# A change to a kernel

A Trainium2 kernel in raw Bass. Each change is traced through the code before it is run; then its result is given, and at the end why.

## The inputs

From the reference program:

~~~python
D_MODEL = 1024
BATCH = 1
SEQ = 256
DEPTH = 2
HEAD_DIM = 64
MIX_WIDTH = D_MODEL
MOBA_HEADS = 6
MLSTM_HEADS = 4
SWA_Q_HEADS = 6
SWA_KV_HEADS = 2
MOBA_WIDTH = MOBA_HEADS * HEAD_DIM
MLSTM_WIDTH = MLSTM_HEADS * HEAD_DIM
SWA_Q_WIDTH = SWA_Q_HEADS * HEAD_DIM
SWA_KV_WIDTH = SWA_KV_HEADS * HEAD_DIM
MOBA_BLOCK = 256
MOBA_TOPK = 3
MOBA_Q_CHUNK = 64
MLSTM_CHUNK = 64
CONV_WIDTH = 4
SWA_WINDOW = 128
ROPE_THETA = 10000.0
D_FF = 4 * D_MODEL
NORM_EPS = 1e-6
IN_SPLITS = (MOBA_WIDTH, MOBA_WIDTH, MOBA_WIDTH, SWA_Q_WIDTH, SWA_KV_WIDTH, SWA_KV_WIDTH, 2 * MLSTM_WIDTH, MLSTM_WIDTH, MLSTM_WIDTH, MLSTM_HEADS, MLSTM_HEADS)
IN_WIDTH = sum(IN_SPLITS)
RET_HEADS = D_MODEL // 128
RET_QK_DIM = 64
RET_V_DIM = 128
RET_QK = RET_HEADS * RET_QK_DIM
RET_V = RET_HEADS * RET_V_DIM
CHUNK = 128
ROPE_BASE = 10000.0
POOL_WINDOWS = (2, 4, 8, 16)
POOL_GROUPS = len(POOL_WINDOWS)
POOL_DIM = D_MODEL // 2
POOL_GROUP_DIM = POOL_DIM // POOL_GROUPS
N_BRANCH = 2
N_MOD = 6
def setup_inputs(seed=0):
    out = dict(first_inputs(seed))
    for name, value in second_inputs(seed + 1).items():
        if name != "x":
            out[name + "_2"] = value
    return out
def setup_inputs(seed=0):
    import zlib
    import numpy as np
    out = dict(_drawn_inputs(seed))
    spreads = {}
    factors = {'conv_b': 4.173,
     'igate_b': 35.783,
     'mlstm_norm': 4.624,
     'moba_q_norm': 8.0,
     'moba_k_norm': 8.0,
     'swa_q_norm': 8.0,
     'swa_k_norm': 8.0,
     'swa_sinks': 3.728,
     'b_ada_2': 8.0,
     'norm1_2': 8.0,
     'pool_scale_2': 6.306,
     'norm2_2': 8.0,
     'final_norm_2': 8.151}
    for name, (base, spread) in spreads.items():
        noise = np.random.default_rng([zlib.crc32(name.encode()), seed]).standard_normal(out[name].shape)
        drawn = base * np.exp(spread * noise) if base else spread * noise
        out[name] = __import__('jax').numpy.asarray(drawn.astype(out[name].dtype))
    for name, factor in factors.items():
        out[name] = (out[name] * factor).astype(out[name].dtype)
    return out
~~~

## The kernel

This version passes the check below. Parts that the changes do not touch are left out, as marked.

~~~python
import math
from contextlib import ExitStack
import concourse.bass as bass
from concourse import mybir
F32 = mybir.dt.float32
F32R = mybir.dt.float32r
ACT = mybir.ActivationFunctionType
ALU = mybir.AluOpType
AX = mybir.AxisListType.X
ds = bass.ds
P = 128
D = 1024
S = 256
# ... lines 14 to 128 left out
def program(nc, consts, x, ln1, w_in, conv_w, conv_b, igate_b, fgate_b, mlstm_norm, moba_q_norm, moba_k_norm,
# ... lines 130 to 133 left out
    with ctx:
# ... lines 135 to 221 left out
            mbc = sb("mbc", [P, 4, S], F32, mix_a)
# ... lines 223 to 265 left out
        slab_used = sem("slab_used")
# ... lines 267 to 294 left out
        f_bc = sem("f_bc"); f_bcsb = sem("f_bcsb"); f_uc = sem("f_uc"); f_ucsb = sem("f_ucsb")
# ... lines 296 to 329 left out
        def _(sp):
            def load(i, dst, src):
                if i >= NS:
                    sp.wait_ge(slab_used, i - NS + 1)
# ... lines 334 to 448 left out
        def _(pool):
# ... lines 450 to 458 left out
            pool.wait_ge(slab_used, 12)
            pool.dma_start(wgrp[:], w_pool_grp_2.rearrange("l g i o -> i (l g) o")).then_inc(s_grp, 16)
            gates = a0[1] + A_AT[C_GATES]
            pool.wait_ge(slab_used, gates - NS + 1)
            nc.gpsimd.memset(raw[:, gates % NS], 0.0).then_inc(zeroed, 1)
            pool.wait_ge(slab_used, a_mlp[1] + 1)
            pool.dma_start(con[:, K_DEC:], consts[:, N_DEC:]).then_inc(s_con2, 16)
        @block.scalar
        def _(act):
# ... lines 468 to 514 left out
            for l in range(LAYERS):
# ... lines 516 to 524 left out
                def spread_max():
                    for n in range(2):
                        act.wait_ge(f_bc, l * 2 + n + 1)
                        nc.scalar.activation(flat(mbc[:, 2 * n:2 * n + 2]), mx[:, 1 + n], ACT.Copy).then_inc(f_bcsb, 1)
                def spread_exp():
                    act.wait_ge(f_uc, l + 1)
                    nc.scalar.activation(ebc[:], mx[:, 0], ACT.Exp, scale=-2.0).then_inc(f_bcsb, 1)
# ... lines 532 to 587 left out
                    if l == 0:
                        act.wait_ge(vec_ready, 2)
                    act.wait_ge(ap_ev, e0 + A_AT[C_XQK + k] + 1)
                    nc.scalar.activation(cv[:, k], proj[:, A_PLACE[C_XQK + k]], ACT.Identity, scale=vec(V_CONVW + l * 16 + 12 + k),
                                         bias=vec(V_CONVB + l * 4 + k)).then_inc(cv_first, 1)
                def weights(h):
                    act.wait_ge(ml_arg, l * 4 + h + 1)
                    nc.scalar.activation(m_w[h // 2][:, h % 2], marg[:, h % 2], ACT.Exp, scale=-1.0).then_inc(ml_w, 1)
                def exps(j):
                    p = PAIRS[j]
                    i = j % 2
                    act.wait_ge(at_nb, l * 6 + j + 1)
                    if j >= 2:
                        act.wait_ge(at_t, l * 6 + j - 1)
                    for n in range(2):
                        for t, (a, b) in enumerate(((0, P), (P, 3 * P))):
                            ins = nc.scalar.activation(pr[i][:, n, a:b], mx[:, n, a:b], ACT.Exp, bias=st_nb[:, i, n, t:t + 1],
                                                       scale=HD ** -0.5, accum_out=st_den[:, i, n, t:t + 1])
                    if p >= 3:
                        for n in range(2):
                            at = l * 6 + 2 * (p - 3) + n
                            ins = nc.scalar.activation(st_es[:, i, n], st_nb[:, i, n], ACT.Exp, bias=sink[:, at:at + 1])
                    ins.then_inc(at_e, 1)
                def turned(j):
                    act.wait_ge(at_t, l * 6 + j + 1)
                    if j >= 1:
                        act.wait_ge(at_o, l * 6 + j)
                    nc.scalar.activation(pT[:], mx[:, 2:4, 0:384], ACT.Copy).then_inc(at_pt, 1)
                def output_hi(j):
                    act.wait_ge(at_o, l * 6 + j + 1)
                    nc.scalar.activation(y_hi[:, W_ORDER[2 + j]].rearrange("p (a t) -> p a t", a=2), mx[:, 2:4, 384:512],
                                         ACT.Copy).then_inc(at_hi, 1)
                if l == 0:
                    for k in range(KT):
                        act.wait_ge(x_ready, (2, 2, 4, 6)[k // 2])
                        nc.scalar.activation(hd_hi[:, k], xT[:, k], ACT.Copy, scale=ln1_of(0)(k)).then_inc(n_hi, 1)
                        if k == 3:
                            ahead(0)
                    act.wait_ge(x_ready, 8)
                    ahead(1)
                    for b in range(4):
                        if b == 3:
                            ahead(2)
                            act.wait_ge(n_acc, 1)
                        nc.scalar.activation(ssq[:] if b == 0 else sqt[:, b % 2], xT[:, 2 * b:2 * b + 2], ACT.Square).then_inc(n_sq, 1)
                    act.dma_start(con[:, K_BLK:N_MASK], consts[:, K_BLK:N_MASK]).then_inc(s_con, 16)
                ahead(5 if l == 0 else 7)
                norm_seed(l * 2)
                ahead(8)
                conv_first(0)
                ahead(10)
                conv_first(1)
                conv_first(2)
                conv_first(3)
                if l == 0:
                    act.dma_start(mask_raw[:], consts[:, N_MASK:N_DEC]).then_inc(s_mask, 16)
                ahead(12)
                forget_log()
                ahead(13)
                ahead(14)
# ... lines 648 to 656 stand in the diff
                weights(0)
                mask_copies()
                ahead(18)
                head_square(1)
                weights(1)
                weights(2)
                ahead(19)
                weights(3)
                values(0)
                head_seed(1)
                ml_denominator()
                values(1)
                ahead(22)
                ml_square()
                ahead(23)
                head_square(2)
                ml_seed()
                head_seed(2)
                ahead(24)
                ml_high()
                exps(0)
                ahead(26)
                head_square(3)
                ahead(27)
                head_seed(3)
                exps(1)
                turned(0)
                head_square(4)
                ahead(28)
                output_hi(0)
                head_seed(4)
                exps(2)
                values(2)
                turned(1)
                output_hi(1)
                ahead(29)
                exps(3)
                turned(2)
                ahead(30)
                output_hi(2)
                exps(4)
                turned(3)
                ahead(31)
                output_hi(3)
                exps(5)
                turned(4)
                output_hi(4)
                ahead(32)
                turned(5)
                output_hi(5)
                ahead(34)
                mlp_hi(0)
                mlp_hi(1)
                mlp_hi(2)
                mlp_squares(0)
                mlp_hi(3)
                mlp_hi(4)
                mlp_hi(5)
                mlp_squares(1)
# ... lines 716 to 722 left out
                for j in range(MLP_UP // 2):
# ... lines 724 to 727 left out
                    act.wait_ge(slab_used, at + 2)
# ... lines 729 to 737 left out
                for n in range(KT):
# ... lines 739 to 741 left out
                    act.wait_ge(slab_used, m0 + MLP_UP + 4 * n + 4)
# ... lines 743 to 903 left out
        def _(dve):
            V = nc.vector
            made = [0]
            def lo_upto(i):
                while made[0] <= min(i, slabs - 1):
                    n = made[0]
                    dve.wait_ge(hi_ready, n + 1)
                    V.tensor_tensor(w_lo[:, n % NS], raw[:, n % NS], w_hi[:, n % NS].bitcast(F32), ALU.subtract).then_inc(lo_ready, 1)
                    made[0] += 1
# ... lines 913 to 1037 left out
            for l in range(LAYERS):
# ... lines 1039 to 1041 left out
                def gates_to_sbuf():
                    at = A_AT[C_GATES]
                    dve.wait_ge(slab_used, p0 + at + 1)
# ... lines 1045 to 1054 left out
                    dve.wait_ge(f_ln, l + 1)
                    c.link(V.scalar_tensor_tensor(gf[:], gf[:], 0.0, g_a[:], ALU.min, ALU.subtract))
                    c.link(V.tensor_tensor_scan(g_F[:], ones4[:], gf[:], 0.0, ALU.mult, ALU.add))
                    c.link(V.tensor_tensor(g_u[:], gi[:], g_F[:], ALU.subtract))
                    V.tensor_tensor_scan(g_M[:], ones4[:], g_u[:], 0.0, ALU.mult, ALU.max).then_inc(f_M, 1)
                    dve.wait_ge(f_M, l + 1)
                def gate_parts():
                    c.link(V.tensor_copy(g_M2[0:4], g_M[:]))
                    V.tensor_tensor(g_M2[32:36], g_M[:], g_M2[0:4].bitcast(F32), ALU.subtract).then_inc(f_parts, 1)
                def bound_parts():
                    c.link(V.tensor_tensor(g_G[:], g_F[:], g_M[:], ALU.add))
                    c.link(V.tensor_scalar(g_G[:], g_G[:], G_HIGH, G_LOW, ALU.min, ALU.max))
                    c.link(V.tensor_copy(g_G2[0:4], g_G[:]))
                    V.tensor_tensor(g_G2[32:36], g_G[:], g_G2[0:4].bitcast(F32), ALU.subtract).then_inc(f_parts, 1)
                def gate_negated():
                    dve.wait_ge(f_uc, l + 1)
                    V.tensor_scalar(nucol[:], mx[:, 3, 0:8], -1.0, None, ALU.mult).then_inc(f_ucsb, 1)
                    dve.wait_ge(f_ucsb, l + 1)
                def to_sbuf(*ix):
                    for i in ix:
                        dve.wait_ge(slab_used, p0 + i + 1)
                        V.tensor_tensor(proj[:, A_PLACE[A_ORDER[i]]], acc[:, i % 3, 0:S], rstd[:, 0:S], ALU.mult).then_inc(ap_ev, 1)
                def convolve(j):
                    for k in range(4):
                        src = proj[:, A_PLACE[C_XQK + k]]
                        if j == 1:
                            dve.wait_ge(cv_first, l * 4 + k + 1)
                        else:
                            c.wait(marks[k])
                        ins = V.scalar_tensor_tensor(cv[:, k, j:], src[:, 0:S - j], vec(V_CONVW + l * 16 + (3 - j) * 4 + k), cv[:, k, j:],
                                                     ALU.mult, ALU.add)
                        if j < 3 or k < 3:
                            marks[k] = c.done(ins)
                        else:
                            ins.then_inc(cv_ready, 1)
                            dve.wait_ge(cv_ready, l + 1)
                def gain_of(chunk):
                    n = 0 if chunk < C_MK else 1 if chunk < C_MV else 2 if chunk < C_SK else 3
                    return vec(V_HN + 2 * n + l)
                def head_norm(g):
                    dve.wait_ge(qk_s, l * 5 + g + 1)
                    r = rr[:, g % 2]
                    c.link(V.scalar_tensor_tensor(seed2[:], seed2[:], -0.5, rv[:, g % 2], ALU.mult, ALU.mult))
                    c.link(V.scalar_tensor_tensor(r, seed2[:], 1.5, r, ALU.add, ALU.mult))
                    for i in range(2):
                        at = proj[:, 2 * g + i]
                        ins = V.scalar_tensor_tensor(at, at, gain_of(QK[g][i]), rr[:, g % 2, i * S:(i + 1) * S], ALU.mult, ALU.mult)
                    ins.then_inc(qk_n, 1)
                    dve.wait_ge(qk_n, l * 5 + g + 1)
                def rope(g):
                    pair = proj[:, 2 * g:2 * g + 2]
                    r3 = rot[:, g % 2].rearrange("p (c t) -> p c t", c=2)
                    dve.wait_ge(qk_rot[g % 2], 64 * (l * (3, 2)[g % 2] + g // 2 + 1))
                    V.tensor_tensor(r3, r3, sin2, ALU.mult).then_inc(qk_sin, 1)
                    c.link(V.tensor_tensor(pair, pair, cos2, ALU.mult))
                    dve.wait_ge(qk_sin, l * 5 + g + 1)
                    V.tensor_tensor(pair, pair, r3, ALU.add).then_inc(qk_rope, 1)
                    dve.wait_ge(qk_rope, l * 5 + g + 1)
                def arguments(h):
                    i = h % 2
                    if h == 0:
                        dve.wait_ge(s_con, 32)
                    dve.wait_ge(f_bcsb, l * 3 + h // 2 + 1)
                    if h >= 2:
                        dve.wait_ge(ml_w, l * 4 + h - 1)
                    V.scalar_tensor_tensor(marg[:, i, 0:S], mbc[:, h], nucol[:, h:h + 1], con[:, K_MT:K_MT + S],
                                           ALU.add, ALU.add)
                    V.scalar_tensor_tensor(marg[:, i, S:384], mbc[:, h, P:S], nucol[:, 4 + h:5 + h], con[:, K_MT:K_MT + P],
                                           ALU.add, ALU.add).then_inc(ml_arg, 1)
                    dve.wait_ge(ml_arg, l * 4 + h + 1)
                def weigh(h):
                    dve.wait_ge(ml_s, l * 2 + h // 2 + 1)
                    dve.wait_ge(ml_w, l * 4 + h + 1)
                    w = m_w[h // 2][:, h % 2]
                    V.scalar_tensor_tensor(w, mx[:, h % 2, 0:384], HD ** -0.5, w,
                                           ALU.mult, ALU.mult).then_inc(ml_p, 1)
                    dve.wait_ge(ml_p, l * 4 + h + 1)
                def ml_gated():
                    dve.wait_ge(ml_nd, l * 4 + 4)
                    dve.wait_ge(ml_xo, l + 1)
                    V.tensor_tensor(m_h, mx[:, 2], flat(proj[:, A_PLACE[C_XO]:A_PLACE[C_XO] + 2]), ALU.mult).then_inc(ml_h, 1)
                    dve.wait_ge(ml_h, l + 1)
                def ml_bounded():
                    dve.wait_ge(ml_d, l + 1)
                    dve.wait_ge(f_bcsb, l * 3 + 3)
                    c.link(V.tensor_tensor(m_d, m_d, ebc[:], ALU.max))
                def ml_variance():
                    dve.wait_ge(ml_ss, l + 1)
                    V.scalar_tensor_tensor(m_v, m_d, HD * EPS, mx[:, 0], ALU.mult, ALU.add).then_inc(ml_v, 1)
                    dve.wait_ge(ml_v, l + 1)
                def ml_normed():
                    dve.wait_ge(ml_rs, l + 1)
                    refine(c, m_r, m_v, m_d)
                    for k in range(2):
                        ins = V.scalar_tensor_tensor(m_h[:, k * S:(k + 1) * S], m_h[:, k * S:(k + 1) * S], vec(V_MLN + l * 2 + k),
                                                     m_r[:, k * S:(k + 1) * S], ALU.mult, ALU.mult)
                    ins.then_inc(ml_g, 1)
                    dve.wait_ge(ml_g, l + 1)
                def ml_low():
                    dve.wait_ge(ml_yh, l + 1)
                    V.tensor_tensor(y_lo[:, 3:5], m_h.rearrange("p (c t) -> p c t", c=2), y_hi[:, 3:5].bitcast(F32),
                                    ALU.subtract).then_inc(ml_y, 1)
                def maxima(j):
                    p = PAIRS[j]
                    i = j % 2
                    dve.wait_ge(at_s, l * 6 + j + 1)
                    c.link(V.tensor_reduce(st_mx[:, i], mx[:, 0:2, 0:384].rearrange("p n (b k) -> p n b k", b=3), AX, ALU.max))
                    c.link(V.tensor_tensor(st_mx[:, i, :, 1:2], st_mx[:, i, :, 1:2], st_mx[:, i, :, 2:3], ALU.max))
                    if p >= 3:
                        at = l * 6 + 2 * (p - 3)
                        ins = V.scalar_tensor_tensor(st_nb[:, i], st_mx[:, i, :, 0:2], -HD ** -0.5,
                                                     negsink[:, at:at + 2].unsqueeze(2).to_broadcast([P, 2, 2]), ALU.mult, ALU.min)
                    else:
                        ins = V.tensor_scalar(st_nb[:, i], st_mx[:, i, :, 0:2], -HD ** -0.5, None, ALU.mult)
                    ins.then_inc(at_nb, 1)
                    dve.wait_ge(at_nb, l * 6 + j + 1)
                def probabilities(j):
                    i = j % 2
                    dve.wait_ge(at_e, l * 6 + j + 1)
                    if PAIRS[j] >= 3:
                        c.link(V.tensor_tensor(st_den[:, i], st_den[:, i], st_es[:, i], ALU.add))
                    c.link(V.reciprocal(st_rec[:, i], st_den[:, i]))
                    for t, (a, b) in enumerate(((0, P), (P, 3 * P))):
                        ins = V.tensor_tensor(pr[i][:, :, a:b], pr[i][:, :, a:b],
                                              st_rec[:, i, :, t:t + 1].to_broadcast([P, 2, b - a]), ALU.mult)
                    ins.then_inc(at_p, 1)
                    dve.wait_ge(at_p, l * 6 + j + 1)
                def outputs(j):
                    dve.wait_ge(at_hi, l * 6 + j + 1)
                    k = W_ORDER[2 + j]
                    V.tensor_tensor(y_lo[:, k].rearrange("p (a t) -> p a t", a=2), mx[:, 2:4, 384:512],
                                    y_hi[:, k].rearrange("p (a t) -> p a t", a=2).bitcast(F32), ALU.subtract).then_inc(at_y, 1)
                    dve.wait_ge(at_y, l * 6 + j + 1)
                def residual(b):
                    if b < 3:
                        dve.wait_ge(bank_done, 3 * l + b + 1)
                    else:
                        dve.wait_ge(slab_used, o0 + A_OUT)
                    pair = xT[:, 2 * b:2 * b + 2]
                    V.tensor_tensor(pair, acc[:, b].rearrange("p (c t) -> p c t", c=2), pair, ALU.add).then_inc(x_ready, 2)
                    dve.wait_ge(x_ready, 8 * (l * 2 + 1) + 2 * b + 2)
                c.done(V.memset(ones4[:], 1.0))
                c.done(V.memset(g_M2[:].bitcast(F32), 0.0))
                c.done(V.memset(g_G2[:].bitcast(F32), 0.0))
                marks = {}
                lo_upto(p0 + 2)
                if l == 0:
                    norm_var(0)
                    lo_upto(p0 + 3)
                    norm_root(0)
                else:
                    lo_upto(p0 + 5)
                    norm_var(l * 2)
                    lo_upto(p0 + 6)
                    norm_root(l * 2)
                to_sbuf(0, 1)
                if l == 0:
                    lo_upto(p0 + 4)
                    lo_upto(p0 + 5)
                    rest_of_vectors()
                    to_sbuf(2)
                    lo_upto(p0 + 6)
                    to_sbuf(3)
                else:
                    lo_upto(p0 + 9)
                    to_sbuf(2, 3)
                lo_upto(p0 + 10)
                gates_to_sbuf()
                convolve(1)
                to_sbuf(5)
                gates_biased()
                lo_upto(p0 + 11)
                to_sbuf(6)
                gate_maxima()
# ... lines 1229 to 1238 stand in the diff
                arguments(0)
                arguments(1)
                lo_upto(p0 + 16)
                to_sbuf(11, 12)
                arguments(2)
                lo_upto(p0 + 17)
                weigh(0)
                arguments(3)
                weigh(1)
                lo_upto(p0 + 19)
                to_sbuf(13)
                weigh(2)
                weigh(3)
                to_sbuf(14)
                rope(0)
                ml_gated()
                head_norm(1)
                ml_bounded()
                lo_upto(p0 + 21)
                to_sbuf(15, 16)
                ml_variance()
                rope(1)
                to_sbuf(17)
                ml_normed()
                maxima(0)
                to_sbuf(18)
                head_norm(2)
                to_sbuf(19)
                lo_upto(p0 + 22)
                ml_low()
                to_sbuf(20)
                lo_upto(p0 + 23)
                maxima(1)
                rope(2)
                probabilities(0)
                head_norm(3)
                to_sbuf(21, 22)
                probabilities(1)
                lo_upto(p0 + 24)
                outputs(0)
                maxima(2)
                rope(3)
                head_norm(4)
                lo_upto(p0 + 25)
                maxima(3)
                probabilities(2)
                outputs(1)
                rope(4)
                lo_upto(p0 + 26)
                maxima(4)
                probabilities(3)
                outputs(2)
                lo_upto(p0 + 27)
                probabilities(4)
                maxima(5)
                outputs(3)
                lo_upto(p0 + 30)
                probabilities(5)
                outputs(4)
# ... lines 1298 to 1367 left out
            for l in range(LAYERS):
# ... lines 1369 to 1371 left out
                def to_sbuf(*chunks):
                    for i in chunks:
                        dve.wait_ge(slab_used, p0 + i + 1)
# ... lines 1375 to 1407 left out
                def pooled(g):
# ... lines 1409 to 1415 left out
                    sums = pad[:, (g + 1) % 2, 16:]
                    cnt = con[:, K_CNT + 16 * g:K_CNT + 16 * (g + 1)]
                    c.done(V.tensor_tensor(few[:], sums[:, 0:16], cnt, ALU.mult))
                    c.link(V.scalar_tensor_tensor(src[:, 16:], sums[:, 16:], 1.0 / (2 << g), src[:, 16:], ALU.mult, ALU.subtract))
                    V.tensor_tensor(src[:, 0:16], few[:], src[:, 0:16], ALU.subtract).then_inc(b_pool, 1)
                    dve.wait_ge(b_pool, l * 4 + g + 1)
                def pool_scaled(g):
                    psc = vec(V_PSC + l * 4 + g)
                    dve.wait_ge(b_grp, l * 4 + g + 1)
                    dve.wait_ge(slab_used, p0 + B_PROJ)
# ... lines 1426 to 1429 left out
                def ret_merged(j):
                    k = B_ARET + j
                    dve.wait_ge(b_ax, l * 2 + 1)
                    dve.wait_ge(slab_used, b_ret0[l] + j + 1)
                    V.tensor_tensor(projb[:, k, 0:S], acc[:, j % 4, 0:S], projb[:, k, 0:S], ALU.mult).then_inc(r_ev, 1)
                def pool_merged(j):
# ... lines 1436 to 1438 left out
                    dve.wait_ge(slab_used, b_pool0[l] + j + 1)
# ... lines 1440 to 1454 left out
                def residual2(j):
                    dve.wait_ge(slab_used, b_out0[l] + j + 1)
# ... lines 1457 to 1624 left out
                for u in range(22):
# ... lines 1626 to 1628 left out
                    dve.wait_ge(slab_used, at + 1)
                    V.tensor_tensor(gate, acc[:, sg % 4, 0:W], rstd[:], ALU.mult).then_inc(g_scaled, 1)
                    lo_upto(at + AHEAD)
                    dve.wait_ge(slab_used, at + 2)
# ... lines 1633 to 1649 left out
                for d in range(22):
# ... lines 1651 to 1657 left out
                    if d == FFO_END[n]:
                        if FFO_WHOLE[n]:
                            dve.wait_ge(slab_used, at + 1)
# ... lines 1661 to 1680 left out
        def _(pe):
# ... lines 1682 to 1704 left out
                for k in range(KT):
                    if before:
                        before(k)
                    ins = both(bank, i, k, rhs(k), first and k == 0, last and k == KT - 1)
                return ins
            def row_chunk(i, n, hi, lo, first, last):
                o = acc[:, n // 2, n % 2 * S:(n % 2 + 1) * S]
                mm(o, w_hi[:, i % NS, n], hi, start=first and n % 2 == 0, stop=False)
                mm(o, w_hi[:, i % NS, n], lo, start=False, stop=False)
                return mm(o, w_lo[:, i % NS, n], hi, start=False, stop=last and n % 2 == 1)
            def norm_sum(v):
                pe.wait_ge(n_acc, N_ACC[v + 1])
                if ADA_DONE[v]:
                    pe.wait_ge(ada_out, ADA_DONE[v])
                if v in TILE_NORMS:
                    mm(mx[:, 0, 0:S], one, ssq[:, 0], start=True, stop=True).then_inc(n_ss, 1)
                else:
                    mm(mx[:, 0, 0:S], one, ssq[:, 0], start=True, stop=False)
                    mm(mx[:, 0, 0:S], one, ssq[:, 1], start=False, stop=True).then_inc(n_ss, 1)
            def ada_sums(g):
                pe.wait_ge(ada_sum, ADA_UNITS * (g + 1))
                if g >= 1:
                    pe.wait_ge(ada_out, g)
                for n in range(4):
                    ins = nc.tensor.transpose(mx[:, 0, n * P:(n + 1) * P], ada_acc[:, g % 2, n * P:(n + 1) * P], ident)
                ins.then_inc(ada_col, 1)
            h_part = lambda k: hd2[:, k]
            def keep_going(n):
                for _ in range(n):
                    mm(acc[:, 2, S:], ident, con[:, 0:K_BLK], start=True, stop=True)
            pe.wait_ge(s_con, 16)
            keep_going(3)
            for b in range(4):
                if b % 2 == 0:
                    pe.wait_ge(s_x[b // 2], 16)
                for k in range(2):
                    for t in range(2):
                        kt = 2 * b + k
                        ins = nc.tensor.transpose(mx[:, b, (2 * k + t) * P:(2 * k + t + 1) * P],
                                                  xtok[:, t, kt * P:(kt + 1) * P], ident)
                ins.then_inc(boot_t, 1)
                if b == 1:
                    pe.wait_ge(s_ln1, 16)
                    nc.tensor.transpose(acc[:, 3, 256:256 + V_LN2], rows[0:V_LN2, 0], con[0:V_LN2, K_ID:K_ID + V_LN2]).then_inc(boot_t, 1)
            keep_going(4)
            def rest_of_vectors():
                pe.wait_ge(s_rows, 8 * 16)
                pe.wait_ge(vec_ready, 1)
                nc.tensor.transpose(acc[:, 3, 0:P], rows[:, 0], ident)
                pe.wait_ge(s_rows2, 10 * 16)
                nc.tensor.transpose(acc[:, 3, P:VECS], rows[0:VECS - P, 1], con[0:VECS - P, K_ID:K_ID + VECS - P])
                pe.wait_ge(s_small, 48)
                mm(acc[:, 3, 256:268], one[0:1, :], sinkrow[:], start=True, stop=True).then_inc(boot_t, 1)
            for l in range(LAYERS):
                p0, o0, m0 = a0[l], a_out[l], a_mlp[l]
                e0 = l * A_PROJ
                def project(*ix):
                    for i in ix:
                        if i >= 3:
# ... lines 1764 to 1770 stand in the diff
                        h = 2 * n + i
                        ins = mm(mx[:, 1 + n, i * S:(i + 1) * S], pick[:, h:h + 1].to_broadcast([36, P]), g_M2[:],
                                 start=True, stop=True)
                    ins.then_inc(f_bc, 1)
                def gate_columns():
                    pe.wait_ge(f_M, l + 1)
                    for t in range(2):
                        mm(mx[:, 3, 4 * t:4 * t + 4], g_u[:, t * P:(t + 1) * P], con[0:4, K_ID:K_ID + 4], start=True, stop=True)
                    pe.wait_ge(f_parts, l * 2 + 2)
                    for n in range(2):
                        ins = mm(mx[:, 0, n * S:(n + 1) * S], pick_pairs[:, 2 * n:2 * n + 2].rearrange("p h d -> p (h d)"),
                                 g_G2[:], start=True, stop=True)
                    ins.then_inc(f_uc, 1)
                def values(b):
                    pe.wait_ge(ap_ev, e0 + A_AT[V_PAIRS[b][1]] + 1)
                    for n, ch in enumerate(V_PAIRS[b]):
                        for t in range(2):
                            o = slice((2 * n + t) * P, (2 * n + t + 1) * P)
                            ins = nc.tensor.transpose(acc[:, 3, o] if b else mx[:, 2, o],
                                                      proj[:, A_PLACE[ch], t * P:(t + 1) * P], ident)
                    ins.then_inc(v_t, 1)
                def sums(g):
                    if g == 0:
                        pe.wait_ge(s_con, 32)
                    pe.wait_ge(qk_sq, l * 5 + g + 1)
                    mm(acc[:, 3], blk, sqq[:], start=True, stop=True).then_inc(qk_ss, 1)
                def ml_scores(k):
                    if k == 0:
                        pe.wait_ge(cv_silu, l + 1)
                    for a, t, n in ((0, 0, S), (S, P, P)):
                        for i in range(2):
                            b = i * HD
                            ins = mm(mx[:, i, a:a + n], cv[b:b + HD, 2 + k, t:t + P], cv[b:b + HD, k, t:t + n], start=True, stop=True)
                    ins.then_inc(ml_s, 1)
                def ml_outputs(k):
                    pe.wait_ge(ml_p, l * 4 + 2 * k + 2)
                    if k == 0:
                        pe.wait_ge(v_sb, l * 3 + 1)
                    for bank in (2, 3):
                        for t, (a, n) in enumerate(((0, S), (S, P))):
                            for i in range(2):
                                b = i * HD
                                lhs = vtok[:, 0, 2 * k + t, b:b + HD] if bank == 2 else one[:, 0:HD]
                                ins = mm(mx[b:b + HD, bank, k * S + t * P:(k + 1) * S], lhs, m_w[k][:, i, a:a + n],
                                         start=t == 0, stop=t == 1)
                    ins.then_inc(ml_nd, 2)
                def at_scores(j):
                    p = PAIRS[j]
                    g = (0, 1, 2, 3, 4, 4)[j]
                    pe.wait_ge(qk_rope, l * 5 + g + 1)
                    if j == 0:
                        pe.wait_ge(m_ready, 1)
                    if j == 4:
                        pe.wait_ge(swp_sb, 32 * l + 32)
                    for i in range(2):
                        if p < 3:
                            mm(mx[:, i, 0:384].rearrange("p (b k) -> p b k", b=3)[:, 0:3:2], ident_r[:],
                               masks[:, 0:P].unsqueeze(1).to_broadcast([P, 2, P]), start=True, stop=False)
                        else:
# ... lines 1830 to 1841 left out
                    pe.wait_ge(at_p, l * 6 + j + 1)
                    for i in range(2):
                        for a in (0, P, 2 * P):
                            ins = nc.tensor.transpose(mx[:, 2 + i, a:a + P], pr[j % 2][:, i, a:a + P], ident)
                    ins.then_inc(at_t, 1)
                def at_outputs(j):
                    p = PAIRS[j]
                    pe.wait_ge(at_pt, l * 6 + j + 1)
                    if j == 0:
                        pe.wait_ge(v_sb, l * 3 + 2)
                    if j == 2:
                        pe.wait_ge(v_sb, l * 3 + 3)
                    def v(i, t):
                        if p < 3:
                            return vtok[:, 1 + p // 2, 2 * (p % 2) + t, i * HD:(i + 1) * HD]
                        kv = (2 * (p - 3) + i) // 3
                        return vtok[:, 2, 2 + t, kv * HD:(kv + 1) * HD]
                    for bank, t, a, first, last in ((2, 0, 0, True, True), (3, 0, P, True, False), (3, 1, 2 * P, False, True)):
                        for i in range(2):
                            ins = mm(mx[i * HD:(i + 1) * HD, bank, 384:512], v(i, t), pT[:, i, a:a + P], start=first, stop=last)
                    ins.then_inc(at_o, 1)
                def ml_sums():
                    pe.wait_ge(ml_sq, l + 1)
                    mm(mx[:, 0], blk, m_sq, start=True, stop=True).then_inc(ml_ss, 1)
                def out_bank(w, b):
                    k = W_ORDER[w]
                    pe.wait_ge(lo_ready, o0 + w + 1)
                    if w == 0 and b < 3:
                        pe.wait_ge(ap_ev, e0 + (22, 23, 21)[b])
                    if w < 2:
                        pe.wait_ge(ml_y, l + 1)
                    else:
                        pe.wait_ge(at_y, l * 6 + w - 1)
                    for n in (2 * b, 2 * b + 1):
                        ins = row_chunk(o0 + w, n, y_hi[:, k], y_lo[:, k], w == 0, w == KT - 1)
                    if b == 3:
                        ins.then_inc(slab_used, 1)
                    elif w == KT - 1:
                        ins.then_inc(bank_done, 1)
                def up_part(k, t0, t1):
                    if t0 == 0:
                        pe.wait_ge(x_ready, 8 * (l * 2 + 1) + 2 * k + 2)
                        pe.wait_ge(lo_ready, m0 + k + 1)
                    for t in range(t0, t1):
                        if k == 0:
                            pe.wait_ge(h_ready, l * 16 + KT + t + 1)
                        ins = both(acc[:, k], m0 + k, t, h_part(t), t == 0, t == KT - 1)
                    if t1 == KT:
                        ins.then_inc(slab_used, 1)
                def up_slab(k):
                    if k < 4:
                        pe.wait_ge(x_ready, 8 * (l * 2 + 1) + 2 * k + 2)
                    else:
                        pe.wait_ge(u_pos, l * 16 + k // 2 - 1)
                    slab_both(m0 + k, h_part, acc[:, k % 4]).then_inc(slab_used, 1)
                project(0, 1, 2)
                if l == 0:
                    rest_of_vectors()
                project(3, 4, 5, 6, 7, 8, 9)
# ... lines 1901 to 1913 stand in the diff
                ml_scores(1)
                pe.wait_ge(qk_r, l * 5 + 1)
                sums(1)
                pe.wait_ge(v_sb, l * 3 + 1)
                pe.wait_ge(f_ucsb, l + 1)
                ml_outputs(0)
                ml_outputs(1)
                pe.wait_ge(qk_r, l * 5 + 2)
                values(1)
                project(15, 16)
                pe.wait_ge(ml_p, l * 4 + 3)
                ml_sums()
                project(17)
                pe.wait_ge(v_sb, l * 3 + 2)
                sums(2)
                pe.wait_ge(ml_v, l + 1)
                pe.wait_ge(ml_p, l * 4 + 4)
                at_scores(0)
                project(18, 19, 20)
                pe.wait_ge(at_e, l * 6 + 1)
                at_scores(1)
                pe.wait_ge(qk_r, l * 5 + 3)
                sums(3)
                project(21, 22)
                pe.wait_ge(ml_h, l + 1)
                pe.wait_ge(ml_d, l + 1)
                turn(0)
                pe.wait_ge(at_e, l * 6 + 2)
                at_scores(2)
                at_outputs(0)
                pe.wait_ge(qk_r, l * 5 + 4)
                sums(4)
                out_bank(0, 0)
                out_bank(0, 1)
                pe.wait_ge(qk_r, l * 5 + 5)
                values(2)
                pe.wait_ge(at_y, l * 6 + 1)
                turn(1)
                out_bank(0, 2)
                out_bank(1, 1)
                out_bank(1, 0)
                out_bank(1, 2)
                pe.wait_ge(at_e, l * 6 + 3)
                at_scores(3)
                at_outputs(1)
                pe.wait_ge(v_sb, l * 3 + 3)
                out_bank(0, 3)
                out_bank(2, 0)
                out_bank(1, 3)
                out_bank(2, 1)
                out_bank(2, 2)
                pe.wait_ge(at_y, l * 6 + 2)
                turn(2)
                pe.wait_ge(at_e, l * 6 + 4)
                at_scores(4)
                at_outputs(2)
                out_bank(2, 3)
                out_bank(3, 2)
                out_bank(3, 0)
# ... lines 1973 to 2005 left out
                norm_sum(l * 2 + 1)
                up_slab(2)
                up_slab(3)
                sums = ada_sums_at(("A", l), 4)
                def ada_after(p):
                    if p in sums:
                        ada_sums(sums[p])
# ... lines 2013 to 2017 left out
                for d in range(32):
# ... lines 2019 to 2021 left out
                    slab_both(m0 + MLP_UP + d, lambda k: u2[:, 8 * s + k], mx[:, 1 + n % 3], first=s == 0, last=s == 3,
                              before=(lambda k: pe.wait_ge(u_ready, l * 16 + 4 * s + k // 2 + 1)) if n == 0 else None,
                              ).then_inc(slab_used, 1)
# ... lines 2025 to 2031 left out
            for l in range(LAYERS):
                p0, f0 = b0[l], b_ffn[l]
                e0 = l * B_PROJ
                def project(*chunks):
                    for i in chunks:
                        if i >= 4:
                            pe.wait_ge(bp_ev, e0 + i - 3)
                        slab(p0 + i, h2, acc[:, i % 4, 0:W],
                             before=(lambda k: pe.wait_ge(h_ready, l * 16 + 32 + k + 1)) if i == 0 else
                             (lambda k: norm_sum(l * 2 + 4) if k == 4 else None) if i == 1 else None).then_inc(slab_used, 1)
# ... lines 2042 to 2083 left out
                def ret_slab(j):
# ... lines 2085 to 2087 left out
                    slab(b_ret0[l] + j, y2, acc[:, j % 4, 0:S]).then_inc(slab_used, 1)
                def pool_slab(j):
# ... lines 2090 to 2094 left out
                    ins.then_inc(slab_used, 1)
                def out_part(j, k0, k1):
# ... lines 2097 to 2106 left out
                    if k1 == KT:
                        ins.then_inc(slab_used, 1)
                def out_slab(j):
                    bank_free(B_RET + B_POOL + j)
                    slab(b_out0[l] + j, y2, acc[:, j % 4, 0:S]).then_inc(slab_used, 1)
                g0 = ADA_PLAN["P", l][0]
                project(0, 1, 2, 3, 4, 5, 6, 7, 8, 9, 10, 11, 12)
                pe.wait_ge(n_var, l * 2 + 5)
                ada_sums(g0 + 0)
                project(13, 14, 15, 16)
                values2(0)
                project(17, 18)
# ... lines 2119 to 2121 left out
                project(19, 20, 21)
                pe.wait_ge(b_vsb, l * 4 + 1)
                values2(2)
                project(22, 23, 24)
                pe.wait_ge(b_p, l * 8 + 1)
                ada_sums(g0 + 1)
                project(25)
# ... lines 2129 to 2132 left out
                project(26)
# ... lines 2134 to 2136 left out
                project(27, 28, 29, 30)
                pe.wait_ge(b_gt, l * 4 + 1)
                ret_outputs(1)
                project(31)
                pe.wait_ge(b_r, l * 4 + 1)
                ret_sums(1)
                project(32, 33, 34)
# ... lines 2144 to 2148 left out
                project(35)
                pe.wait_ge(b_vsb, l * 4 + 4)
                ret_sums(2)
                project(36)
                pe.wait_ge(b_p, l * 8 + 7)
                grouped(0)
                project(37, 38)
# ... lines 2156 to 2159 left out
                project(39)
                pe.wait_ge(b_r, l * 4 + 3)
                ret_sums(3)
                project(40, 41, 42, 43)
# ... lines 2164 to 2189 left out
                sums = ada_sums_at(("F", l), 4)
                def ada_after(p):
                    if p in sums:
                        ada_sums(sums[p])
                for s in range(FFN_IN):
# ... lines 2195 to 2198 left out
                    slab(f0 + s, h2, acc[:, s % 4, 0:W],
                         before=(lambda t: pe.wait_ge(h_ready, l * 16 + 40 + t + 1)) if s == 0 else
                         (lambda t: norm_sum(l * 2 + 5) if t == 4 else None) if s == 1 else None).then_inc(slab_used, 1)
# ... lines 2202 to 2205 left out
                for d in range(22):
# ... lines 2207 to 2217 left out
                    ins.then_inc(slab_used, 1)
# ... lines 2219 to 2243 left out
~~~

## The check

Each version is built for the chip and then run in the instruction-level simulator with its race detector on. The run must end, and the outputs must be finite and agree with the reference within bounds. A version can fail by a data race, a semaphore race, a deadlock, NaN or inf, wrong values, a read of memory that it has not written, or a refusal by the build. The simulator fills memory that was never written with NaN and refuses most reads of bytes that still belong to an earlier tile. The race detector takes semaphore waits and drains, with what follows from them, as order. Queue order serves between TensorE's matmuls and transposes, except in the row-tile case below; on another engine it does not order a compute instruction's write after an earlier compute instruction's read, whatever the distance. It also counts as data races, when nothing orders them, two engines on one PSUM bank and 32-partition quadrant, reads included; two matmuls from different row tiles of one tiling mode into one bank and quadrant; and two Pool instructions in which different Q7 cores both read or both write the same 16 partitions, the cores being counted from each operand's start partition. A wait on an engine's compute instruction covers its earlier compute instructions. Most reads of SBUF or PSUM bytes last written under another tensor's name are refused, padding included.

## Change 1, to the kernel above

~~~diff
--- before.py
+++ after.py
@@ -648,9 +648,9 @@
                 head_square(0)
                 head_seed(0)
                 ahead(15)
+                spread_exp()
                 conv_silu()
                 spread_max()
-                spread_exp()
                 ahead(16)
                 output_gate()
                 nc.scalar.preload_act_table_set(LOG_EXP)
@@ -1229,10 +1229,11 @@
                 to_sbuf(7)
                 gate_parts()
                 convolve(2)
+                bound_parts()
                 to_sbuf(8)
+                lo_upto(p0 + 12)
+                convolve(3)
                 lo_upto(p0 + 14)
-                convolve(3)
-                bound_parts()
                 gate_negated()
                 head_norm(0)
                 to_sbuf(9, 10)
@@ -1764,7 +1765,8 @@
                             pe.wait_ge(ap_ev, e0 + i - 2)
                         slab(p0 + i, hd2, acc[:, i % 3, 0:S],
                              before=(lambda k: pe.wait_ge(h_ready, l * 16 + k + 1)) if i == 0 else
-                             (lambda k: norm_sum(l * 2) if k == (4 if l else 7) else None) if i == 1 else None).then_inc(slab_used, 1)
+                             (lambda k: norm_sum(l * 2) if k == (4 if l else 7) else None) if i == 1 else
+                             (lambda k: sums(0) if k == 3 else None) if i == 10 else None).then_inc(slab_used, 1)
                 def gate_rows(n):
                     pe.wait_ge(f_parts, l * 2 + 1)
                     for i in range(2):
@@ -1901,13 +1903,11 @@
                 gate_rows(0)
                 gate_rows(1)
                 project(10)
-                sums(0)
-                project(11)
                 gate_columns()
-                project(12)
+                project(11, 12)
+                pe.wait_ge(f_bcsb, l * 3 + 2)
+                ml_scores(0)
                 pe.wait_ge(f_bcsb, l * 3 + 3)
-                ml_scores(0)
-                pe.wait_ge(f_bcsb, l * 3 + 2)
                 values(0)
                 project(13, 14)
                 pe.wait_ge(ml_p, l * 4 + 2)
~~~

### Trace

1. The diff, hunk by hunk.
- ACT: `spread_exp()` moves ahead of `conv_silu()` and `spread_max()`. It touches f_uc, f_bcsb, mx bank 0 and ebc.
- DVE: `bound_parts()` moves up to just after `convolve(2)`, and `lo_upto(p0 + 12)` and `convolve(3)` move ahead of `lo_upto(p0 + 14)`. They touch g_G, g_G2, f_parts, cv and w_lo.
- PE `project`: slab i == 10 gets a `before` hook running `sums(0)` at k == 3. It touches acc bank 3, qk_sq and qk_ss.
- PE main order: `gate_columns()` comes right after `project(10)`. Before `ml_scores(0)` the wait is now f_bcsb >= l*3+2, and before `values(0)` it is l*3+3.

2. Does the hook disturb slab 10's accumulation? Slab 10 writes `acc[:, 10 % 3]`, bank 1, while `sums(0)` writes `acc[:, 3]`. The banks differ, so no `first_mm` of one clears the other's bits. `sums(0)` waits for qk_sq >= l*5+1. In ACT's order `head_square(0)` precedes `head_seed(0)`, `ahead(15)` and `spread_exp()`, so that wait does not depend on anything later.

3. Can the earlier `spread_exp` deadlock? It waits `f_uc >= l + 1`, which `gate_columns` raises. `gate_columns` needs f_M and `f_parts >= l * 2 + 2`. DVE gives f_parts its first increment in `gate_parts` and its second in `bound_parts`, now before `to_sbuf(8)`. `project(10)` needs ap_ev e0+8, that is, evictions through index 7, which are earlier on DVE. `gate_negated` needs only f_uc. `project(11)` needs e0+9, from `to_sbuf(8)`, also earlier. The printed chain has no cycle.

4. Do the reordered DVE lines keep their operands? `bound_parts` reads g_F and g_M, finished under the f_M wait in `gate_maxima`. It writes g_G and g_G2 through links and f_parts. `convolve(3)` still waits for `marks[k]`. `lo_upto` counts its own progress, so splitting 12 from 14 leaves the same sequence of slabs. This closes.

5. PE bank reuse after the swap: f_bcsb per layer now counts exp = l*3+1, max n=0 = l*3+2, max n=1 = l*3+3. `ml_scores(0)` writes mx banks 0 and 1. Exp reads bank 0 and max n=0 reads bank 1, so +2 covers both. `values(0)` writes `mx[:, 2]`, read by max n=1, and +3 covers it. The PE waits match the new order.

6. Do the DVE waits match too? `arguments(h)` has `dve.wait_ge(f_bcsb, l * 3 + h // 2 + 1)` and then reads `mbc[:, h]`. The definition is not in the diff. For l=0, h=0 the threshold is 1, now met by `nc.scalar.activation(ebc[:], mx[:, 0], ...)`. The write of `mbc[:, 0:2]` raises the count only to 2. For h=1 the threshold is again 1. For h=2 it is 2, while `mbc[:, 2:4]` is finished at 3. For l=1 the numbers are 4, 4, 5 against 5, 5, 6: each is one increment short.

7. Does another wait on DVE cover the mbc write? Before `arguments(0)` come `gate_negated` (f_uc, a PE increment preceding exp), `head_norm(0)` (qk_s, from `head_seed(0)`, earlier on ACT), and `to_sbuf(9, 10)` (slab_used p0+10 and p0+11, PE work issued before `gate_columns` or not waiting for f_bcsb). At h=0 `s_con` concerns only constants. `lo_upto(p0 + 14)` rests on hi parts made before `ahead(15)`. The next hi slab, `ahead(16)`, follows `spread_max`, but `lo_upto(p0 + 16)` stands after `arguments(1)`. So nothing orders ACT's copy into mbc with DVE's reads of heads 0 and 1.

8. `ml_bounded` waits `l * 3 + 3` and reads ebc, which is safely earlier. Between exp and max, ACT also runs `conv_silu()`, which lengthens the window before mbc is filled. The Trainium skill's overview says engines run in parallel and synchronize only through semaphores, so ACT's queue order cannot protect DVE.

9. Weighing: the hook, the dependency chain and the PE banks hold. The f_bcsb thresholds in `arguments` are unordered against the mbc writes on every schedule. If the read actually came first, it could meet unwritten or aliased bytes in mix_a, but that depends on timing. The unordered write and read of mbc is certain, so a data race is the forecast.

Verdict before the run: it fails with a data race (chance of passing: 3 in 100).

### Result

The version failed with a data race.

~~~text
RaceCondition: Single-core race (core 0)
READ(mbc) without proper synchronization with prior op WRITE(mbc) which is Activation instruction #57, but this READ is only synchronized with Activation instructions through #54.
Prior Instruction I-1395 : ACT Activation wait:S[f_bc]>=1 out=[dt.float32@mbc_set:[[1024, 128], [1, 512]]] in=[dt.float32@mx_set+512:[[2048, 128], [1, 512]], 0, 1, 0] func=ActivationFunctionType.Copy  update:S[f_bcsb]++1
Current Instruction I-3867 : DVE TensorScalarPtr wait:S[f_bcsb]>=1 out=[dt.float32@marg_set:[[768, 128], [1, 256]]] in=[dt.float32@mbc_set:[[1024, 128], [1, 256]], dt.float32@nucol_set:[[8, 128], [1, 1]], dt.float32@con_set+896:[[3008, 128], [1, 256]]] op0=AluOpType.add reverse0=False op1=AluOpType.add reverse1=False apply_transpose=False is_tensor_scalar_addr=False is_scalar_tensor_tensor=True is_tensor_tensor_scan=False negate_second_output=False 
~~~

## Trying a fix

Step 6 found this. Activation's copy into mbc (I-1395) waits `S[f_bc]>=1`; the DVE read in `arguments(0)` (I-3867) waits only `S[f_bcsb]>=1`, which the moved `spread_exp()` satisfies. The thresholds in `arguments` must rise by one for both halves; restoring ACT's order would undo the change.

~~~diff
--- before.py
+++ after.py
@@ -1115,5 +1115,5 @@
                     if h == 0:
                         dve.wait_ge(s_con, 32)
-                    dve.wait_ge(f_bcsb, l * 3 + h // 2 + 1)
+                    dve.wait_ge(f_bcsb, l * 3 + h // 2 + 2)
                     if h >= 2:
                         dve.wait_ge(ml_w, l * 4 + h - 1)
~~~

Heads 0 and 1 now wait for 2 and heads 2 and 3 for 3, per layer offset by `l * 3`, the counts at which their `mbc` halves are written. The top count equals the three increments per layer. `spread_max()` needs only `gate_rows` and, through `conv_silu()`, likely earlier convolutions, so no cycle appears. The remaining risk is a left-out alias of `ebc`, or a later race that this one hid. Chance of passing: 88 in 100.

The patched version passed the check.

The pass confirms the raised thresholds; the patched version was not run on a chip. The patch cures the fault and gives up no part of the change. `ml_bounded` still waits for 3, though `ebc` is ready at 1, but `arguments(2)` has waited for 3 already. "would undo the change" is false: as a cure ACT's old order takes back one hunk and, with it, the swapped PE waits of the last. "needs only `gate_rows`" is too: `spread_exp()`, now earlier on ACT, needs `gate_columns`. The convolution remark guessed at left-out lines.

## Why change 1 failed

A count names a write only by its place in the order of the increments. Before the change `spread_max()` came first, so the old thresholds meant the halves of `mbc`. The deciding rule is the Trainium skill's overview: engines run in parallel and synchronize only through semaphores. A chip would be exposed too, since DVE may read `mbc` before ACT has written it.

The trace in hindsight. The forecast was right. Steps 6 and 7 decided it: step 6 set the thresholds against the new counts for both layers, and step 7 looked for another wait that covers the `mbc` write.

Step 7 rests in part on left-out lines: the body of `ahead`, which likely makes the hi slabs, is not printed, nor is that of `head_seed`. The message settles that doubt for head 0, whose read it reports as unordered after the copy; `arguments(1)` follows at once with the same threshold, and the only other wait between is on DVE's own `ml_arg`.

Step 9 goes too far where it calls the thresholds in `arguments` unordered against the `mbc` writes on every schedule. For heads 2 and 3 the threshold is one short as well, but `lo_upto(p0 + 16)` stands before `arguments(2)`. If `ahead(16)` makes that hi slab, as step 7 takes it, its wait on `hi_ready` already covers `spread_max()`, which is earlier on ACT. The body of `ahead` is left out, and the message says nothing of these heads.

The pass of the patched version, with the rest of the change kept, supports steps 2 to 5 on the hook in slab 10, the dependency chain, the DVE reordering and the PE waits. It agrees with step 8 that the unchanged wait in `ml_bounded` is enough.

To carry over. When a change reorders instructions that increment one shared counting semaphore, recompute what each count now stands for and check every wait on it on every engine, including waits in functions that the diff does not touch.
